# A change to a kernel

A Trainium2 kernel in Tile. Each change is traced through the code before it is run; then its result is given, and at the end why.

## The inputs

From the reference program:

~~~python
D_MODEL = 1024
BATCH = 1
SEQ = 512
DEPTH = 2
M_HEADS = 4
M_HEAD_DIM = 128
M_WIDTH = M_HEADS * M_HEAD_DIM
M_CONV = 4
M_CHUNK = 128
M_INIT = -1e30
ROPE_DIM = 64
ROPE_THETA = 10000.0
S_HEADS = 8
S_HEAD_DIM = ROPE_DIM
S_WIDTH = S_HEADS * S_HEAD_DIM
S_KV_RANK = 256
IDX_HEADS = 4
IDX_DIM = ROPE_DIM
IDX_TOPK_MAX = 256
S_QBLOCK = 64
DA_HEADS = 4
DA_HEAD_DIM = ROPE_DIM
DA_V_DIM = 2 * DA_HEAD_DIM
DA_WIDTH = DA_HEADS * DA_V_DIM
DA_QBLOCK = 128
N_BRANCH = 3
BRANCH_WIDTH = 512
FF_DIM = ((8 * D_MODEL + 3 * 256 - 1) // (3 * 256)) * 256
EPS = 1e-6
_SEG_SIZES = (
    2 * M_WIDTH,
    M_WIDTH,
    M_WIDTH,
    2 * M_HEADS,
    S_WIDTH,
    S_KV_RANK,
    IDX_HEADS * IDX_DIM,
    IDX_DIM,
    IDX_HEADS,
    2 * DA_HEADS * DA_HEAD_DIM,
    2 * DA_HEADS * DA_HEAD_DIM,
    DA_WIDTH,
    N_BRANCH * D_MODEL,
)
IN_COLS = sum(_SEG_SIZES)
EXPAND = 2
D_INNER = EXPAND * D_MODEL
NEG = -1e30
A_WIDTH = D_INNER // 2
POOL_SIZES = (2, 4, 8, 16)
B_GROUPS = 4
def setup_inputs(seed=0):
    out = dict(first_inputs(seed))
    for name, value in second_inputs(seed + 1).items():
        if name != "x":
            out[name + "_2"] = value
    return out
def setup_inputs(seed=0):
    import zlib
    import numpy as np
    out = dict(_drawn_inputs(seed))
    spreads = {}
    factors = {'b_gate': 6.873,
     'mlstm_conv_b': 3.14,
     'mlstm_norm_g': 5.177,
     'dsa_kv_norm_g': 8.0,
     'dsa_q_norm_g': 8.0,
     'dsa_k_norm_g': 8.0,
     'diff_q_norm_g': 4.37,
     'diff_k_norm_g': 4.245,
     'diff_lambda': 4.205,
     'diff_out_norm_g': 3.55,
     'even_norm_2': 7.877,
     'even_pool_scale_2': 8.0,
     'even_bs_2': 8.0,
     'odd_norm_2': 8.0}
    for name, (base, spread) in spreads.items():
        noise = np.random.default_rng([zlib.crc32(name.encode()), seed]).standard_normal(out[name].shape)
        drawn = base * np.exp(spread * noise) if base else spread * noise
        out[name] = __import__('jax').numpy.asarray(drawn.astype(out[name].dtype))
    for name, factor in factors.items():
        out[name] = (out[name] * factor).astype(out[name].dtype)
    return out
~~~

## The kernel

This version passes the check below. Parts that the changes do not touch are left out, as marked.

~~~python
import math
from contextlib import ExitStack
import concourse.bass as bass
import concourse.tile as tile
from concourse import mybir
from concourse._compat import with_exitstack
from concourse.masks import make_identity
FT = mybir.dt.float32
FR = mybir.dt.float32r
AF = mybir.ActivationFunctionType
OP = mybir.AluOpType
AX = mybir.AxisListType
P = 128
D = 1024
T = 512
NT = T // P
KD = D // P
# ... lines 18 to 21 left out
C_MQK, C_MV, C_MO, C_IF, C_SQ, C_CKV, C_IK, C_DQ, C_DK, C_DV, C_G = (
    0, 1024, 1536, 2048, 2056, 2568, 3080, 3148, 3660, 4172, 4684)
SLOTS = 8
NDIL = 3
DILS = (1, 4, 16)
POOLS = (2, 4, 8, 16)
class Net:
    def __init__(self, ctx, tc, ins, out, dumps=None):
        self.tc, self.nc, self.ins, self.out = tc, tc.nc, ins, out
        self.dumps = dumps or {}
        self.n = 0
        pool = lambda name, **kw: ctx.enter_context(tc.tile_pool(name=name, bufs=1, **kw))
        self.cp = pool("cp")
        self.wp = pool("wp")
        self.sp = pool("sp")
        self.tp = pool("tp")
        self.pp = pool("pp", space=bass.MemoryType.PSUM)
        self.dp = pool("dp", space=bass.MemoryType.DRAM)
    def tile(self, pool, shape, tag, bufs, dt=FT):
# ... lines 41 to 51 stand in the diff
        return self.tile(self.tp, (P, n), "small", 40)
    def ps(self, tag="g", shape=(P, T)):
        return self.tile(self.pp, shape, tag, {"g": 4, "s": 2, "t": 2}[tag])
    def dump(self, name, ap):
        if name in self.dumps:
# ... lines 57 to 63 stand in the diff
            lo = self.tile(self.wp, (P, a, b), "wlo", 4, FR)
            f = lambda t: t.rearrange("p a b -> p (a b)")
# ... lines 66 to 68 left out
    def units(self, w, r0, nk, c0, n):
        step = max(1, 1024 // n)
        out = []
        for k in range(0, nk, step):
            kn = min(step, nk - k)
            src = w[r0 + k * P:r0 + (k + kn) * P, c0:c0 + n].rearrange("(k p) n -> p k n", p=P)
            hi, lo = self.unit(src, kn, n)
            out += [(hi[:, j, :], lo[:, j, :]) for j in range(kn)]
        return out
    def gemm(self, x, w, n, evac, side, tail):
        nc = self.nc
        nk = len(w)
        no = NT if side == "A" else n // P
        wide = n if side == "A" else T
        ps = [self.ps("g") for _ in range(no)]
        def step(k, o):
            xh, xl = x[k]
            wh, wl = w[k]
            s = slice(o * P, (o + 1) * P)
            if side == "A":
                ops = ((xh[:, s], wh), (xh[:, s], wl), (xl[:, s], wh))
            else:
                ops = ((wh[:, s], xh), (wh[:, s], xl), (wl[:, s], xh))
            for j, (a, b) in enumerate(ops):
                nc.tensor.matmul(ps[o][:, :wide], a, b, start=(k == 0 and j == 0), stop=(k == nk - 1 and j == 2))
        for k in range(nk - tail):
            for o in range(no):
                step(k, o)
# ... lines 97 to 103 stand in the diff
    def rstd(self, ss, n, count):
        nc = self.nc
        ms = self.small(n)
        nc.vector.tensor_scalar(ms, ss, 1.0 / count, EPS, op0=OP.mult, op1=OP.add)
        r = self.small(n)
# ... lines 109 to 120 stand in the diff
    def transpose4(self, srcs):
        tr = self.ps("t")
        for j, s in enumerate(srcs):
            self.nc.tensor.transpose(tr[:, j * P:(j + 1) * P], s, self.ident)
        return tr
    def setup(self):
        nc, ins = self.nc, self.ins
        cp = self.cp
# ... lines 129 to 132 left out
        self.xd = [ins["x"][0, i * P:(i + 1) * P, :] for i in range(NT)]
# ... lines 134 to 140 stand in the diff
        self.xT = [(self.xh[:, k, :], self.xl[:, k, :]) for k in range(KD)]
        self.master = cp.tile([P, T], FT, name="master")
        nc.gpsimd.memset(self.master, 0.0)
        self.tri = self.master[:, 3 * P:]
        nc.gpsimd.affine_select(self.tri, self.tri, pattern=[[-1, P]], compare_op=OP.is_ge, fill=NEG,
                                base=0, channel_multiplier=1)
# ... lines 147 to 152 left out
        self.last = cp.tile([P, P], FT, name="last")
        nc.gpsimd.memset(self.last, 0.0)
        nc.gpsimd.affine_select(self.last, self.last, pattern=[[0, P]], compare_op=OP.not_equal, fill=1.0,
# ... lines 156 to 163 stand in the diff
        xn = [self.tmp(), self.tmp()]
        ss = self.small(2)
# ... lines 166 to 174 left out
    def norm(self, g1d):
        gb = self.s4((P, D))
        self.bcast_load(gb, g1d)
        for i in range(NT):
            xn = self.normed(i, gb)
            for hf in range(2):
                tr = self.transpose4([xn[hf][:, j * P:(j + 1) * P] for j in range(4)])
                tr3 = tr.rearrange("p (k t) -> p k t", t=P)
                ks, ts = slice(hf * 4, hf * 4 + 4), slice(i * P, (i + 1) * P)
                self.split(self.xh[:, ks, ts], self.xl[:, ks, ts], tr3)
    @staticmethod
    def swapped(ap3):
# ... lines 187 to 210 stand in the diff
        self.bcast_load(g, g1d)
        nc.vector.tensor_mul(c, self.rc, g[:, None, :].to_broadcast([P, NT, 64]))
        for a, b in ((0, 32), (32, 0)):
# ... lines 214 to 221 stand in the diff
    def scores(self, ps, w, q, k, ts):
        nc = self.nc
        nc.tensor.matmul(ps[:, :w], q[0][:, ts], k[0][:, :w], start=True, stop=False)
        nc.tensor.matmul(ps[:, :w], q[0][:, ts], k[1][:, :w], start=False, stop=False)
# ... lines 226 to 232 stand in the diff
        return s
    def probs_T(self, p, w, dst):
        nc = self.nc
        tr = self.ps("t")
        for j in range(w // P):
            nc.tensor.transpose(tr[:, j * P:(j + 1) * P], p[:, j * P:(j + 1) * P], self.ident)
        nc.scalar.copy(dst[:, :w], tr[:, :w])
    def indexer(self, iq, ik, iw):
        nc = self.nc
        bias = [self.tri]
        for i in range(1, NT):
            w = (i + 1) * P
            wk = self.tile(self.tp, (P, w), "tk", 3)
            for h in range(4):
                ps = self.ps("s")
# ... lines 248 to 254 stand in the diff
                else:
                    nc.vector.scalar_tensor_tensor(wk, r[:, :w], iw[:, i, h:h + 1], wk, op0=OP.mult, op1=OP.add)
            dg = wk[:, i * P:w]
            nc.gpsimd.affine_select(dg, dg, pattern=[[-1, P]], compare_op=OP.is_ge, fill=-BIG,
                                    base=0, channel_multiplier=1)
            for _ in range(16):
                m8 = self.small(8)
                nc.vector.max(m8, wk)
                nc.vector.match_replace(wk, m8, wk, -3.4e38)
            nc.vector.tensor_scalar(wk, wk, -3.35e38, NEG, op0=OP.is_gt, op1=OP.mult)
            bias.append(wk)
        return bias
    def dsa(self, q, k, v, bias, yT):
# ... lines 268 to 302 stand in the diff
                pr = []
                for c in range(2):
                    hp = slice(c * 64, c * 64 + 64)
# ... lines 306 to 309 left out
                r = self.small(2)
                nc.vector.reciprocal(r, tot)
# ... lines 312 to 322 stand in the diff
                ss = self.small(1)
                nc.scalar.activation(sq, y[:, i, :], AF.Square, accum_out=ss)
# ... lines 325 to 328 left out
    def lam(self, lam2d, li):
# ... lines 330 to 337 left out
        nc.vector.reduce_sum(s, pr, axis=AX.X)
        nc.scalar.activation(s, s, AF.Exp)
        out = self.tile(self.tp, (P, 1), "lamn", 1)
# ... lines 341 to 347 stand in the diff
        nc.scalar.copy(z[:, 3:3 + T], ps)
        y = self.tmp()
        nc.vector.tensor_scalar(y, z[:, 0:T], cw[:, 0, j:j + 1], cb[:, j:j + 1], op0=OP.mult, op1=OP.add)
        for a in range(1, 4):
# ... lines 352 to 358 stand in the diff
        S = (P, NT, 4)
# ... lines 360 to 362 left out
        nc.scalar.activation(e, a, AF.Exp, scale=-1.0)
# ... lines 364 to 374 left out
        ps = self.ps("t")
        nc.tensor.matmul(ps[:, :16], self.upto, lf.rearrange("p a b -> p (a b)"), start=True, stop=True)
        b = self.tile(self.tp, S, "gb2", 2)
        c = self.tile(self.tp, S, "gb2", 2)
# ... lines 379 to 385 stand in the diff
        nc.vector.memset(mp, NEG)
        C = None
# ... lines 388 to 399 stand in the diff
            nc.vector.reduce_max(mm[:, 0:4], dm, axis=AX.X)
# ... lines 401 to 412 left out
            nc.vector.tensor_scalar(e[:, 12:16], mm[:, 4:8], -1.0, None, op0=OP.mult)
# ... lines 414 to 438 stand in the diff
                    nc.vector.tensor_add(den[:, h:h + 1], den[:, h:h + 1], it[:, P:P + 1])
                else:
# ... lines 441 to 449 stand in the diff
                    else:
                        nc.vector.scalar_tensor_tensor(newC[:, h, :], C[:, h, :], e[:, 4 + h:5 + h], cp[:, :P + 1],
                                                       op0=OP.mult, op1=OP.add)
                sq = self.tile(self.tp, (P, P), "sq", 2)
# ... lines 454 to 462 left out
            r = self.rstd(ss, 4, P)
# ... lines 464 to 470 stand in the diff
            for pr in range(2):
                hi, lo = yT.pairs[pr]
                self.split(hi[:, :, ts], lo[:, :, ts], tr3[:, pr * 2:pr * 2 + 2, :])
    def chunks(self, n):
        out = Chunks()
        for a in range(0, n, 2):
            w = min(2, n - a)
            hi, lo = self.s4((P, w, T), FR), self.s4((P, w, T), FR)
# ... lines 479 to 497 stand in the diff
        w = ins["w_in"][li]
        self.norm(ins["norm_mix_g"][li])
        cgs, sgs = self.lay((P, 4, NT, 64)), self.lay((P, 4, NT, 64))
        cs = {n: self.rope_gains(ins[f"{n}_norm_g"][li], cgs[:, j], sgs[:, j])
              for j, n in enumerate(("dsa_q", "dsa_k", "diff_q", "diff_k"))}
        gkv = self.tile(self.tp, (P, 256), "gkv", 1)
        self.bcast_load(gkv, ins["dsa_kv_norm_g"][li])
        gout = self.tile(self.tp, (P, P), "gout", 1)
        self.bcast_load(gout, ins["diff_out_norm_g"][li])
        lamn, keep = self.lam(ins["diff_lambda"][li], li)
        nc.vector.tensor_scalar(gout, gout, keep, None, op0=OP.mult)
        gm2 = self.tile(self.tp, (P, T), "gm2", 1)
        self.bcast_load(gm2, ins["mlstm_norm_g"][li].rearrange("h d -> (h d)"))
        nc.vector.tensor_scalar(gm2, gm2, 0.5, None, op0=OP.mult)
        ifb = self.tile(self.tp, (P, 8), "ifb", 1)
        self.bcast_load(ifb, ins["mlstm_gate_b"][li])
        bg = self.tile(self.tp, (P, 24), "bg", 1)
        self.columns(ins["b_gate"][li].rearrange("(j p) -> j p", p=P), 24, bg)
        nc.vector.tensor_scalar(bg, bg, 0.5, None, op0=OP.mult)
        cw = self.tile(self.tp, (P, 4, 8), "cw", 1)
        self.columns(ins["mlstm_conv_w"][li].rearrange("a (j p) -> (a j) p", p=P), 32, cw.rearrange("p a j -> p (a j)"))
        cb = self.tile(self.tp, (P, 8), "cb", 1)
        self.columns(ins["mlstm_conv_b"][li].rearrange("(j p) -> j p", p=P), 8, cb)
        ckvT = self.chunks(2)
        iqs = [self.s4((P, 2, T), FR) for _ in range(2)]
        ck_hi, ck_lo = ckvT.pairs[0]
        def evac(i, ps):
            ts = slice(i * P, (i + 1) * P)
            sq = self.tmp()
            ss = self.small(1)
            nc.scalar.activation(sq[:, :256], ps[:, :256], AF.Square, accum_out=ss)
            r = self.rstd(ss, 1, 256)
            nat = self.tmp((P, 4, P))
            nc.vector.scalar_tensor_tensor(nat[:, 0:2, :].rearrange("p a b -> p (a b)"), ps[:, :256], r, gkv,
                                           op0=OP.mult, op1=OP.mult)
            self.rope(nat[:, 2:4, :].rearrange("p a (b d) -> p (a b) d", d=64),
                      ps[:, 256:].rearrange("p (h d) -> p h d", d=64), self.rc[:, i, :], self.rs[:, i, :], 4)
            tr = self.transpose4([nat[:, j, :] for j in range(4)]).rearrange("p (a t) -> p a t", t=P)
            self.split(ck_hi[:, :, ts], ck_lo[:, :, ts], tr[:, 0:2, :])
            for pr in range(2):
                self.split(iqs[pr][:, 0, ts], iqs[pr][:, 1, ts], tr[:, 2 + pr, :])
        self.gemm(self.xT, self.units(w, 0, KD, C_CKV, T), T, evac, "A", KD)
        iks = self.s4((P, 2, T), FR)
        iw = self.tile(self.tp, (P, NT, 4), "iw", 1)
        gt = self.tile(self.tp, (P, NT, 8), "gt", 1)
        uw = self.tile(self.wp, (P, KD, 76), "wraw", 2)
        nc.sync.dma_start(uw[:, :, 0:68], w[:, C_IK:C_IK + 68].rearrange("(k p) n -> p k n", p=P))
        nc.sync.dma_start(uw[:, :, 68:76], w[:, C_IF:C_IF + 8].rearrange("(k p) n -> p k n", p=P))
        uh = self.tile(self.wp, (P, KD, 76), "whi", 4, FR)
        ul = self.tile(self.wp, (P, KD, 76), "wlo", 4, FR)
        self.split(uh, ul, uw)
        def evac(i, ps):
            ts = slice(i * P, (i + 1) * P)
            nat = self.tmp((P, 2, 64))
            self.rope(nat[:, 0:1, :], ps[:, None, 0:64], self.rc[:, i, :], self.rs[:, i, :], 1)
            nc.vector.tensor_copy(nat[:, 1, :], nat[:, 0, :])
            nc.vector.tensor_scalar(iw[:, i, :], ps[:, 64:68], 0.0625, None, op0=OP.mult)
            nc.vector.tensor_add(gt[:, i, :], ps[:, 68:76], ifb)
            tr = self.ps("t")
            nc.tensor.transpose(tr[:, :P], nat.rearrange("p a b -> p (a b)"), self.ident)
# ... lines 558 to 625 stand in the diff
        wg, wd = ins["w_gate_up"][li], ins["w_down"][li]
        for f0, fn in ((0, 12), (12, 10)):
            hT = self.chunks(fn)
            for g0 in range(0, fn, 4):
                gn = min(4, fn - g0)
                sg = [None] * gn
                def evac_g(o, ps):
                    th = self.tmp()
# ... lines 634 to 636 left out
                def evac_u(o, ps):
                    nc.vector.tensor_mul(sg[o], sg[o], ps)
                    self.split(*hT[g0 + o], sg[o])
# ... lines 640 to 646 stand in the diff
        out = self.chunks(KD) if last else None
        for g in range(2):
            th = [None] * 4
# ... lines 650 to 669 left out
    def even(self):
        nc, ins = self.nc, self.ins
        w = ins["even_w_in_2"][0]
        self.norm(ins["even_norm_2"][0])
        A = D
        v = [self.s4((P, A)) for _ in range(NT)]
        for half in range(2):
            def evac(i, ps):
                nc.scalar.copy(v[i][:, half * T:(half + 1) * T], ps)
# ... lines 679 to 685 stand in the diff
        bsb = self.lay((P, 4, P))
        self.bcast_load(bsb.rearrange("p g t -> p (g t)"), ins["even_bs_2"][0].rearrange("g t -> (g t)"))
        psc = self.tile(self.tp, (P, 8), "cb", 1)
        self.columns(ins["even_pool_scale_2"][0].rearrange("(j p) -> j p", p=P), 8, psc)
        inv = self.tile(self.tp, (P, 4, 16), "cw", 1)
# ... lines 691 to 695 left out
        for g in range(2):
            um = [None] * 4
            def evac_u(o, ps):
# ... lines 699 to 705 left out
                nc.vector.tensor_add(um[o].rearrange("p (n t) -> p n t", t=P), mx.rearrange("p (n t) -> p n t", t=P),
# ... lines 707 to 719 stand in the diff
            sg = [None] * 4
            def evac_a(o, ps):
                grp = g * 2 + o // 2
                win = POOLS[grp]
                pad = 16
                a = self.tile(self.tp, (P, T + pad), "pad", 2)
                nc.vector.memset(a[:, :pad], 0.0)
# ... lines 727 to 733 stand in the diff
                    cur, st = nx, st * 2
# ... lines 735 to 756 left out
    def odd(self):
        nc, ins = self.nc, self.ins
        w = ins["odd_w_in_2"][0]
# ... lines 760 to 766 stand in the diff
        offs = (0, 256, 256 + T)
        for sl in range(SLOTS):
            bias = self.lay((P, 256 + 2 * T))
            for g in range(NDIL):
                slope = float(2.0 ** (-8.0 * (g * SLOTS + sl + 1) / (NDIL * SLOTS)))
                c = slice(offs[g], offs[g + 1] if g < 2 else None)
                nc.vector.tensor_scalar(bias[:, c], dist[:, c], -slope / scale, None, op0=OP.mult)
            qk = [[None] * 3, [None] * 3]
            for part in range(2):
                st = [self.s4((P, 2, T), FR) for _ in range(NDIL)]
                def evac(o, ps):
# ... lines 778 to 785 stand in the diff
            sg = self.tmp()
            def evac_gc(o, ps):
# ... lines 788 to 794 stand in the diff
                ss = []
                for g in range(NDIL):
                    j0 = max(0, i - 1) if g == 0 else 0
                    wd = (i + 1 - j0) * P
                    bs = bias[:, (256 - wd if g == 0 else offs[g] + T - wd):(256 if g == 0 else offs[g] + T)]
# ... lines 800 to 816 stand in the diff
                                         start=(g == 0 and j == 0), stop=(g == 2 and j == wd // P - 1))
                t1 = self.small(1)
                nc.vector.reduce_sum(t1, tot, axis=AX.X)
                nc.vector.reciprocal(t1, t1)
                nc.scalar.activation(yn[:, i, :], yp[:, :P], AF.Copy, scale=t1)
# ... lines 822 to 828 stand in the diff
                     cw[:, 0:3, :].rearrange("p a j -> p (a j)"))
        y = self.chunks(8)
        for g in range(2):
# ... lines 832 to 835 left out
            def evac_x(o, ps):
                z = self.tile(self.tp, (P, T + 16), "pad", 2)
# ... lines 838 to 842 left out
                for a in range(1, 3):
                    nc.vector.scalar_tensor_tensor(t, z[:, a:a + T], cw[:, a, j:j + 1], t, op0=OP.mult, op1=OP.add)
# ... lines 845 to 851 stand in the diff
                self.split(*y[g * 4 + o], t)
# ... lines 853 to 856 left out
    def slot_units(self, w, part, sl):
        out = []
        for k in range(0, KD, 2):
            c0 = part * NDIL * D + sl * P
# ... lines 861 to 867 stand in the diff
                hi = self.tile(self.wp, (P, 2, 3 * P), "whi", 4, FR)
# ... lines 869 to 883 left out
class Chunks(list):
# ... lines 885 to 896 stand in the diff
    net.setup()
    for li in range(2):
# ... lines 899 to 914 left out
    dist = [np.where((d0 >= 0) & (d0 <= 128), d0, far)]
# ... lines 916 to 927 left out
def kernel(**inputs):
# ... lines 929 to 934 left out
    arrays, ins = {}, {}
    for n, a in given.items():
        arrays[f"in_{n}_dram"] = a
        ins[n] = nc.dram_tensor(f"in_{n}_dram", a.shape, mybir.dt.from_np(a.dtype), kind="ExternalInput").ap()
# ... lines 939 to 943 left out
~~~

## The check

Each version is built for the chip and then run in the instruction-level simulator with its race detector on. The run must end, and the outputs must be finite and agree with the reference within bounds. A version can fail by a data race, a semaphore race, a deadlock, NaN or inf, wrong values, a read of memory that it has not written, or a refusal by the build. The simulator fills memory that was never written with NaN and refuses most reads of bytes that still belong to an earlier tile. Tile gives a tile its slot at its first write; tiles of one tag take their slots in the order in which the code first writes them, while other ready work may be reordered; a deadlock over slots is found when the kernel is built.

## Change 1, to the kernel above

~~~diff
--- before.py
+++ after.py
@@ -41,11 +41,17 @@
         self.n += 1
         return pool.tile(list(shape), dt, name=f"{tag}_{self.n}", tag=tag, bufs=bufs)
     def s4(self, shape=(P, 2, T), dt=FT):
-        return self.tile(self.sp, shape, "s4", 18, dt)
+        return self.tile(self.sp, shape, "s4", 12, dt)
     def tmp(self, shape=(P, T), dt=FT):
-        return self.tile(self.tp, shape, "tmp", 6, dt)
-    def att(self, shape=(P, T), dt=FT):
-        return self.tile(self.tp, shape, "att", 6, dt)
+        return self.tile(self.tp, shape, "tmp", 7, dt)
+    def att(self, tag, shape=(P, T)):
+        return self.tile(self.tp, shape, f"a{tag}", {"s": 6, "pt": 3, "y": 2}[tag])
+    def ld(self, src, shape=(P, NT, P)):
+        t = self.tile(self.tp, shape, "ld", 5)
+        self.nc.scalar.dma_start(t, src)
+        return t
+    def scratch(self):
+        return self.tile(self.dp, (NT, P, T), "scr", 10)
     def lay(self, shape):
         return self.tile(self.cp, shape, "lay", 2)
     def small(self, n):
@@ -57,7 +63,7 @@
             self.nc.sync.dma_start(self.dumps[name], ap)
     def unit(self, src, a, b):
         nc = self.nc
-        with self.tc.high_priority(offset=400):
+        with self.tc.high_priority(offset=200000):
             raw = self.tile(self.wp, (P, a, b), "wraw", 2)
             nc.sync.dma_start(raw, src)
             hi = self.tile(self.wp, (P, a, b), "whi", 4, FR)
@@ -97,7 +103,8 @@
         for o in range(no):
             for k in range(max(0, nk - tail), nk):
                 step(k, o)
-            evac(o, ps[o])
+            with self.tc.high_priority(offset=100000):
+                evac(o, ps[o])
     def split(self, hi, lo, src):
         self.nc.scalar.activation(hi, src, AF.Copy)
         self.nc.vector.tensor_sub(lo, src, hi.bitcast(FT))
@@ -109,12 +116,12 @@
         nc.gpsimd.tensor_tensor(r, ms, self.nhalf[:, :n], op=OP.pow)
         return r
     def bcast_load(self, dst, src1d):
-        self.nc.gpsimd.dma_start(dst, bass.AP(tensor=src1d.tensor, offset=src1d.offset,
+        self.nc.sync.dma_start(dst, bass.AP(tensor=src1d.tensor, offset=src1d.offset,
                                               ap=[[0, P]] + [list(q) for q in src1d.ap]))
     def columns(self, src2d, rows, dst):
         nc = self.nc
         t = self.tmp((P, P))
-        nc.gpsimd.dma_start(t[:rows, :], src2d)
+        nc.sync.dma_start(t[:rows, :], src2d)
         tr = self.ps("t")
         nc.tensor.transpose(tr[:, :rows], t[:rows, :], self.ident[:rows, :rows])
         nc.vector.tensor_copy(dst, tr[:, :rows])
@@ -134,7 +141,7 @@
         self.x = []
         for i in range(NT):
             t = self.s4((P, D))
-            nc.scalar.dma_start(t, self.xd[i])
+            nc.sync.dma_start(t, self.xd[i])
             self.x.append(t)
         self.xh = cp.tile([P, KD, T], FR, name="xh")
         self.xl = cp.tile([P, KD, T], FR, name="xl")
@@ -156,8 +163,8 @@
                                 base=-(P - 1), channel_multiplier=1)
         self.rc = cp.tile([P, NT, 64], FT, name="rc")
         self.rs = cp.tile([P, NT, 64], FT, name="rs")
-        nc.gpsimd.dma_start(self.rc, ins["rope_c"].rearrange("(i p) d -> p i d", p=P))
-        nc.gpsimd.dma_start(self.rs, ins["rope_s"].rearrange("(i p) d -> p i d", p=P))
+        nc.sync.dma_start(self.rc, ins["rope_c"].rearrange("(i p) d -> p i d", p=P))
+        nc.sync.dma_start(self.rs, ins["rope_s"].rearrange("(i p) d -> p i d", p=P))
     def normed(self, i, gb):
         nc = self.nc
         x = self.x[i]
@@ -187,24 +194,24 @@
         v = ap3.rearrange("p h (t d) -> p h t d", t=2)
         return bass.AP(tensor=v.tensor, offset=v.offset + 32,
                        ap=[list(q) for q in v.ap][:2] + [[-32, 2], [1, 32]])
-    def rope(self, out3, z3, c2, s2, h):
-        nc = self.nc
-        t1 = self.tmp((P, h, 64))
-        t2 = self.tmp((P, h, 64))
-        nc.vector.tensor_mul(t1, z3, c2[:, None, :].to_broadcast([P, h, 64]))
+    def rope(self, out3, z3, c2, s2, h, t2=None):
+        nc = self.nc
+        t2 = self.tmp((P, h, 64)) if t2 is None else t2
         s4 = s2.rearrange("p (o t d) -> p o t d", o=1, t=2).to_broadcast([P, h, 2, 32])
         nc.vector.tensor_mul(t2.rearrange("p h (t d) -> p h t d", t=2), self.swapped(z3), s4)
-        nc.vector.tensor_add(out3, t1, t2)
-    def head_norm_rope(self, ps, out3, c2, s2):
-        nc = self.nc
-        sq = self.tmp()
+        nc.vector.tensor_mul(out3, z3, c2[:, None, :].to_broadcast([P, h, 64]))
+        nc.vector.tensor_add(out3, out3, t2)
+    def head_norm_rope(self, ps, c2, s2):
+        nc = self.nc
+        h3 = lambda t: t.rearrange("p (h d) -> p h d", d=64)
+        sq, zn = self.tmp(), self.tmp()
         nc.scalar.activation(sq, ps, AF.Square)
         ss = self.small(8)
-        nc.vector.reduce_sum(ss, sq.rearrange("p (h d) -> p h d", d=64), axis=AX.X)
+        nc.vector.reduce_sum(ss, h3(sq), axis=AX.X)
         r = self.rstd(ss, 8, 64)
-        zn = self.tmp((P, 8, 64))
-        nc.vector.tensor_mul(zn, ps.rearrange("p (h d) -> p h d", d=64), r[:, :, None].to_broadcast([P, 8, 64]))
-        self.rope(out3, zn, c2, s2, 8)
+        nc.vector.tensor_mul(h3(zn), h3(ps), r[:, :, None].to_broadcast([P, 8, 64]))
+        self.rope(h3(zn), h3(zn), c2, s2, 8, h3(sq))
+        return zn
     def rope_gains(self, g1d, c, s):
         nc = self.nc
         g = self.tile(self.tp, (P, 64), "g64", 2)
@@ -214,8 +221,11 @@
             nc.vector.tensor_mul(s[:, :, a:a + 32], self.rs[:, :, a:a + 32],
                                  g[:, None, b:b + 32].to_broadcast([P, NT, 32]))
         return c, s
-    def pair_stack(self, nat, pair):
-        tr = self.transpose4([nat[i].rearrange("p h d -> p (h d)")[:, pair * P:(pair + 1) * P] for i in range(NT)])
+    def pair_load(self, scr, pair):
+        return self.ld(scr[:, :, pair * P:(pair + 1) * P].rearrange("i p c -> p i c"))
+    def pair_stack(self, scr, pair):
+        nat = self.pair_load(scr, pair)
+        tr = self.transpose4([nat[:, i, :] for i in range(NT)])
         st = self.s4(dt=FR)
         self.split(st[:, 0, :], st[:, 1, :], tr)
         return st
@@ -226,7 +236,7 @@
         nc.tensor.matmul(ps[:, :w], q[1][:, ts], k[0][:, :w], start=False, stop=True)
     def softmax(self, ps, w, bias, scale, total):
         nc = self.nc
-        s = self.att()
+        s = self.att("s")
         m = self.small(1)
         nc.vector.tensor_tensor_reduce(s[:, :w], ps[:, :w], bias, -scale, BIG, op0=OP.add, op1=OP.min, accum_out=m)
         nc.scalar.activation(s[:, :w], s[:, :w], AF.Exp, bias=m, scale=-1.0, accum_out=total)
@@ -248,7 +258,7 @@
                 pr, hp = h // 2, slice((h % 2) * 64, (h % 2) * 64 + 64)
                 self.scores(ps, w, [iq[pr][hp, a, :] for a in range(2)], [ik[hp, a, :] for a in range(2)],
                             slice(i * P, (i + 1) * P))
-                r = self.att()
+                r = self.att("s")
                 nc.scalar.activation(r[:, :w], ps[:, :w], AF.Relu)
                 if h == 0:
                     nc.vector.tensor_scalar(wk, r[:, :w], iw[:, i, 0:1], 0.0, op0=OP.mult, op1=OP.add)
@@ -268,35 +278,34 @@
         nc = self.nc
         for pair in range(4):
             qs, ks = self.pair_stack(q, pair), self.pair_stack(k, pair)
-            y = self.att((P, NT, P))
+            vn = self.pair_load(v, pair)
+            y = self.att("y", (P, NT, P))
             for i in range(NT):
                 w = (i + 1) * P
-                tot = self.small(2)
-                yp = self.ps("s")
                 for c in range(2):
                     hp = slice(c * 64, c * 64 + 64)
                     ps = self.ps("s")
                     self.scores(ps, w, [qs[hp, a, :] for a in range(2)], [ks[hp, a, :] for a in range(2)],
                                 slice(i * P, (i + 1) * P))
-                    p = self.softmax(ps, w, bias[i], 0.125, tot[:, c:c + 1])
-                    pt = self.att()
+                    tot = self.small(1)
+                    p = self.softmax(ps, w, bias[i], 0.125, tot)
+                    pt = self.att("pt")
                     self.probs_T(p, w, pt)
-                    h = pair * 2 + c
+                    yp = self.ps("t")
                     for j in range(i + 1):
-                        nc.tensor.matmul(yp[:, c * 64:c * 64 + 64], pt[:, j * P:(j + 1) * P], v[j][:, h, :],
+                        nc.tensor.matmul(yp[:, :64], pt[:, j * P:(j + 1) * P], vn[:, j, hp],
                                          start=(j == 0), stop=(j == i))
-                r = self.small(2)
-                nc.vector.reciprocal(r, tot)
-                nc.vector.tensor_mul(y[:, i, :].rearrange("p (c d) -> p c d", d=64),
-                                     yp[:, :P].rearrange("p (c d) -> p c d", d=64),
-                                     r[:, :, None].to_broadcast([P, 2, 64]))
+                    r = self.small(1)
+                    nc.vector.reciprocal(r, tot)
+                    nc.scalar.activation(y[:, i, hp], yp[:, :64], AF.Copy, scale=r)
             tr = self.transpose4([y[:, i, :] for i in range(NT)])
             self.split(yT[pair][0], yT[pair][1], tr)
     def diff(self, q, k, v, lamn, gout, yT):
         nc = self.nc
         for h in range(4):
             qs, ks = self.pair_stack(q, h), self.pair_stack(k, h)
-            y = self.att((P, NT, P))
+            vn = self.pair_load(v, h)
+            y = self.att("y", (P, NT, P))
             for i in range(NT):
                 w = (i + 1) * P
                 tot = self.small(2)
@@ -312,11 +321,11 @@
                 kap = self.small(1)
                 nc.vector.tensor_scalar(kap, r[:, 1:2], tot[:, 0:1], lamn, op0=OP.mult, op1=OP.mult)
                 nc.vector.scalar_tensor_tensor(pr[0][:, :w], pr[1][:, :w], kap, pr[0][:, :w], op0=OP.mult, op1=OP.add)
-                pt = self.att()
+                pt = self.att("pt")
                 self.probs_T(pr[0], w, pt)
-                yp = self.ps("s")
+                yp = self.ps("t")
                 for j in range(i + 1):
-                    nc.tensor.matmul(yp[:, :P], pt[:, j * P:(j + 1) * P], v[j][:, h * P:(h + 1) * P],
+                    nc.tensor.matmul(yp[:, :P], pt[:, j * P:(j + 1) * P], vn[:, j, :],
                                      start=(j == 0), stop=(j == i))
                 nc.scalar.activation(y[:, i, :], yp[:, :P], AF.Copy, scale=r[:, 0:1])
                 sq = self.tile(self.tp, (P, P), "sq", 2)
@@ -341,7 +350,7 @@
         nc.vector.tensor_sub(out, s[:, 1:2], s[:, 0:1])
         nc.vector.tensor_scalar(out, out, -init, None, op0=OP.add)
         return out, 1.0 - init
-    def conv_silu(self, ps, cw, cb, j, dst):
+    def conv_silu(self, ps, cw, cb, j):
         nc = self.nc
         z = self.tile(self.tp, (P, T + 16), "pad", 2)
         nc.vector.memset(z[:, :3], 0.0)
@@ -352,7 +361,8 @@
             nc.vector.scalar_tensor_tensor(y, z[:, a:a + T], cw[:, a, j:j + 1], y, op0=OP.mult, op1=OP.add)
         th = self.tmp()
         nc.scalar.activation(th, y, AF.Tanh, scale=0.5)
-        nc.vector.scalar_tensor_tensor(dst, th, 1.0, y, op0=OP.add, op1=OP.mult)
+        nc.vector.scalar_tensor_tensor(th, th, 1.0, y, op0=OP.add, op1=OP.mult)
+        return th
     def gates_if(self, gt):
         nc = self.nc
         f = gt[:, :, 4:8]
@@ -379,7 +389,7 @@
         nc.vector.tensor_copy(b, ps[:, :16].rearrange("p (a b) -> p a b", b=4))
         nc.vector.tensor_sub(c, gt[:, :, 0:4], b)
         return c, b
-    def mlstm(self, q, k, kn, v, og, c, b, yT):
+    def mlstm(self, q, k, v, og, c, b, yT):
         nc = self.nc
         dh = P ** -0.5
         mp = self.small(4)
@@ -388,12 +398,19 @@
         for n in range(NT):
             ts = slice(n * P, (n + 1) * P)
             cn, bn = c[:, n, :], b[:, n, :]
-            dg = self.att((P, 4, P))
+            qn, kT = (self.ld(a[:, :, ts].rearrange("h p t -> p h t")) for a in (q, k))
+            vn = self.ld(v[n], (P, T))
+            on = self.ld(og[n], (P, T))
+            if n < NT - 1:
+                tr = self.transpose4([kT[:, h, :] for h in range(4)])
+                kn = self.att("s", (P, 4, P))
+                nc.scalar.copy(kn.rearrange("p h d -> p (h d)"), tr)
+            dg = self.att("pt", (P, 4, P))
             nc.vector.tensor_mul(dg, self.ident[:, None, :].to_broadcast([P, 4, P]),
                                  cn[:, :, None].to_broadcast([P, 4, P]))
             cb = self.ps("s")
             nc.tensor.matmul(cb, self.ones, dg.rearrange("p h s -> p (h s)"), start=True, stop=True)
-            dm = self.att((P, 4, P))
+            dm = self.att("s", (P, 4, P))
             nc.vector.tensor_add(dm, cb.rearrange("p (h s) -> p h s", s=P),
                                  self.tri[:, None, :].to_broadcast([P, 4, P]))
             mm = self.small(8)
@@ -414,25 +431,25 @@
             nc.scalar.activation(e, e, AF.Exp)
             den = self.small(4)
             ss = self.small(4)
-            y = self.att((P, 4, P))
+            y = self.att("y", (P, 4, P))
             for h in range(4):
                 nc.scalar.activation(dm[:, h, :], dm[:, h, :], AF.Exp, bias=nm[:, h:h + 1])
                 sp = self.ps("s")
-                nc.tensor.matmul(sp[:, :P], q[:, h, ts], k[:, h, ts], start=True, stop=True)
+                nc.tensor.matmul(sp[:, :P], qn[:, h, :], kT[:, h, :], start=True, stop=True)
                 nc.vector.scalar_tensor_tensor(dm[:, h, :], sp[:, :P], 0.25 * dh, dm[:, h, :], op0=OP.mult, op1=OP.mult,
                                                accum_out=den[:, h:h + 1])
             tr = self.transpose4([dm[:, h, :] for h in range(4)])
-            wt = self.att()
+            wt = self.att("pt")
             nc.scalar.copy(wt, tr)
             if n < NT - 1:
-                newC = self.tile(self.tp, (P, 4, P + 1), "tk", 3)
+                newC = self.tile(self.tp, (P, 4, P + 1), "mc", 2)
             for h in range(4):
                 hs = slice(h * P, (h + 1) * P)
                 num = self.ps("s")
-                nc.tensor.matmul(num[:, :P], wt[:, hs], v[n][:, hs], start=True, stop=True)
+                nc.tensor.matmul(num[:, :P], wt[:, hs], vn[:, hs], start=True, stop=True)
                 if n > 0:
                     qc = self.ps("s")
-                    nc.tensor.matmul(qc[:, :P + 1], q[:, h, ts], C[:, h, :], start=True, stop=True)
+                    nc.tensor.matmul(qc[:, :P + 1], qn[:, h, :], C[:, h, :], start=True, stop=True)
                     it = self.tile(self.tp, (P, P + 1), "inter", 2)
                     nc.scalar.activation(it, qc[:, :P + 1], AF.Copy, scale=e[:, 8 + h:9 + h])
                     nc.vector.tensor_add(y[:, h, :], num[:, :P], it[:, :P])
@@ -441,9 +458,9 @@
                     nc.vector.tensor_copy(y[:, h, :], num[:, :P])
                 if n < NT - 1:
                     kw = self.tile(self.tp, (P, P), "kw", 2)
-                    nc.vector.tensor_scalar(kw, kn[h][:, n, :], e[:, h:h + 1], 0.25 * dh, op0=OP.mult, op1=OP.mult)
+                    nc.vector.tensor_scalar(kw, kn[:, h, :], e[:, h:h + 1], 0.25 * dh, op0=OP.mult, op1=OP.mult)
                     cp = self.ps("t")
-                    nc.tensor.matmul(cp[:, :P], kw, v[n][:, hs], start=True, stop=True)
+                    nc.tensor.matmul(cp[:, :P], kw, vn[:, hs], start=True, stop=True)
                     nc.tensor.matmul(cp[:, P:P + 1], kw, self.ones[:, 0:1], start=True, stop=True)
                     if n == 0:
                         nc.vector.tensor_copy(newC[:, h, :], cp[:, :P + 1])
@@ -464,7 +481,7 @@
             f = self.small(4)
             nc.vector.tensor_mul(f, r, rd)
             for h in range(4):
-                nc.vector.scalar_tensor_tensor(y[:, h, :], y[:, h, :], f[:, h:h + 1], og[n][:, h * P:(h + 1) * P],
+                nc.vector.scalar_tensor_tensor(y[:, h, :], y[:, h, :], f[:, h:h + 1], on[:, h * P:(h + 1) * P],
                                                op0=OP.mult, op1=OP.mult)
             tr = self.transpose4([y[:, h, :] for h in range(4)])
             tr3 = tr.rearrange("p (h t) -> p h t", t=P)
@@ -479,19 +496,19 @@
             out.pairs.append((hi, lo))
             out += [(hi[:, j, :], lo[:, j, :]) for j in range(w)]
         return out
-    def project(self, src, w, r0, scale):
+    def project(self, src, w, r0, scale, keep=True):
         nc = self.nc
         n = len(src)
         old = self.xd
         self.xd = [self.tile(self.dp, (P, D), "xd", 8) for _ in range(NT)]
-        self.x = [self.s4((P, D)) for _ in range(NT)]
+        self.x = [self.s4((P, D)) for _ in range(NT)] if keep else None
         for half in range(2):
             c = slice(half * T, (half + 1) * T)
             def evac(i, ps):
-                t = self.x[i][:, c]
-                nc.scalar.dma_start(t, old[i][:, c])
+                t = self.x[i][:, c] if keep else self.tmp()
+                nc.sync.dma_start(t, old[i][:, c])
                 nc.vector.scalar_tensor_tensor(t, ps, scale, t, op0=OP.mult, op1=OP.add)
-                nc.scalar.dma_start(self.xd[i][:, c], t)
+                nc.sync.dma_start(self.xd[i][:, c], t)
             self.gemm(src, self.units(w, r0, n, half * T, T), T, evac, "A", 4)
     def layer(self, li):
         nc, ins = self.nc, self.ins
@@ -558,68 +575,62 @@
             self.split(iks[:, 0, ts], iks[:, 1, ts], tr[:, :P])
         self.gemm(self.xT, [(uh[:, k, :], ul[:, k, :]) for k in range(KD)], 76, evac, "A", KD)
         def heads(name):
-            nat = [self.s4((P, 2, 8, 64)) for _ in range(2)]
-            nat = [nat[i // 2][:, i % 2] for i in range(NT)]
+            scr = self.scratch()
             def evac(i, ps):
-                self.head_norm_rope(ps, nat[i], cs[name][0][:, i, :], cs[name][1][:, i, :])
-            return nat, evac
+                nc.sync.dma_start(scr[i], self.head_norm_rope(ps, cs[name][0][:, i, :], cs[name][1][:, i, :]))
+            return scr, evac
         def plain():
-            nat = [self.s4((P, 2, T)) for _ in range(2)]
-            nat = [nat[i // 2][:, i % 2] for i in range(NT)]
+            scr = self.scratch()
             def evac(i, ps):
-                nc.scalar.copy(nat[i], ps)
-            return nat, evac
-        q, ev = heads("dsa_q")
-        self.gemm(self.xT, self.units(w, 0, KD, C_SQ, T), T, ev, "A", 4)
-        bias = self.indexer(iqs, iks, iw)
+                nat = self.tmp()
+                nc.scalar.copy(nat, ps)
+                nc.sync.dma_start(scr[i], nat)
+            return scr, evac
+        def convs(part):
+            scr = self.scratch()
+            def evac(o, ps):
+                nc.sync.dma_start(scr[o], self.conv_silu(ps, cw, cb, part * 4 + o))
+            return scr, evac
+        def out_gate():
+            scr = self.scratch()
+            def evac(i, ps):
+                og = self.tmp()
+                nc.scalar.activation(og, ps, AF.Tanh, scale=0.5)
+                nc.vector.scalar_tensor_tensor(og, og, 1.0, gm2, op0=OP.add, op1=OP.mult)
+                nc.sync.dma_start(scr[i], og)
+            return scr, evac
+        def segment(col, made, side="A"):
+            scr, ev = made
+            self.gemm(self.xT, self.units(w, 0, KD, col, T), T, ev, side, 4)
+            return scr
         wkv = ins["dsa_w_kv_up"][li]
-        k, ev = heads("dsa_k")
-        self.gemm(ckvT, self.units(wkv, 0, 2, 0, T), T, ev, "A", 2)
-        v, ev = plain()
-        self.gemm(ckvT, self.units(wkv, 0, 2, T, T), T, ev, "A", 2)
-        v = [t.rearrange("p (h d) -> p h d", d=64) for t in v]
-        self.acc = [None] * KD
-        yb = self.chunks(4)
-        self.dsa(q, k, v, bias, yb)
-        self.dump(f"yb{li}", yb.pairs[0][0].bitcast(FT))
-        q, ev = heads("diff_q")
-        self.gemm(self.xT, self.units(w, 0, KD, C_DQ, T), T, ev, "A", 4)
-        k, ev = heads("diff_k")
-        self.gemm(self.xT, self.units(w, 0, KD, C_DK, T), T, ev, "A", 4)
-        v, ev = plain()
-        self.gemm(self.xT, self.units(w, 0, KD, C_DV, T), T, ev, "A", 4)
-        self.branch(li, 1, yb, bg)
+        dq = segment(C_DQ, heads("diff_q"))
+        dk = segment(C_DK, heads("diff_k"))
+        dv = segment(C_DV, plain())
         yc = self.chunks(4)
-        self.diff(q, k, v, lamn, gout, yc)
+        self.diff(dq, dk, dv, lamn, gout, yc)
         self.dump(f"yc{li}", yc.pairs[0][0].bitcast(FT))
-        mq = [self.s4((P, 2, T)) for _ in range(2)]
-        mk = [self.s4((P, 2, T)) for _ in range(2)]
-        kn = [self.s4((P, 2, NT, P)) for _ in range(2)]
-        def evac_qk(part):
-            def evac(o, ps):
-                dst = (mq, mk)[part][o // 2][:, o % 2, :]
-                self.conv_silu(ps, cw, cb, part * 4 + o, dst)
-                if part:
-                    tr = self.transpose4([dst[:, n * P:(n + 1) * P] for n in range(NT)])
-                    nc.scalar.copy(kn[o // 2][:, o % 2].rearrange("p a b -> p (a b)"), tr)
-            return evac
-        self.gemm(self.xT, self.units(w, 0, KD, C_MQK, T), T, evac_qk(0), "B", 4)
-        self.gemm(self.xT, self.units(w, 0, KD, C_MQK + T, T), T, evac_qk(1), "B", 4)
-        v, ev = plain()
-        self.gemm(self.xT, self.units(w, 0, KD, C_MV, T), T, ev, "A", 4)
-        og = [self.s4((P, 2, T)) for _ in range(2)]
-        og = [og[i // 2][:, i % 2] for i in range(NT)]
-        def evac(i, ps):
-            nc.scalar.activation(og[i], ps, AF.Tanh, scale=0.5)
-            nc.vector.scalar_tensor_tensor(og[i], og[i], 1.0, gm2, op0=OP.add, op1=OP.mult)
-        self.gemm(self.xT, self.units(w, 0, KD, C_MO, T), T, evac, "A", 4)
-        self.branch(li, 2, yc, bg)
+        mq = segment(C_MQK, convs(0), "B")
+        mk = segment(C_MQK + T, convs(1), "B")
+        mv = segment(C_MV, plain())
+        og = segment(C_MO, out_gate())
         ya = self.chunks(4)
         c, b = self.gates_if(gt)
-        sel = lambda t, h: t[h // 2][:, h % 2, :]
-        self.mlstm(HeadSel(mq), HeadSel(mk), [kn[h // 2][:, h % 2] for h in range(4)], v, og, c, b, ya)
+        self.mlstm(mq, mk, mv, og, c, b, ya)
         self.dump(f"ya{li}", ya.pairs[0][0].bitcast(FT))
-        mT = self.branch(li, 0, ya, bg, last=True)
+        sq = segment(C_SQ, heads("dsa_q"))
+        sk, ev = heads("dsa_k")
+        self.gemm(ckvT, self.units(wkv, 0, 2, 0, T), T, ev, "A", 2)
+        sv, ev = plain()
+        self.gemm(ckvT, self.units(wkv, 0, 2, T, T), T, ev, "A", 2)
+        self.acc = [None] * KD
+        bias = self.indexer(iqs, iks, iw)
+        self.branch(li, 2, yc, bg)
+        yb = self.chunks(4)
+        self.dsa(sq, sk, sv, bias, yb)
+        self.dump(f"yb{li}", yb.pairs[0][0].bitcast(FT))
+        self.branch(li, 0, ya, bg)
+        mT = self.branch(li, 1, yb, bg, last=True)
         self.project(mT, ins["w_out"][li], 0, 0.5)
         self.dump(f"xm{li}", self.x[0])
         self.norm(ins["norm_ffn_g"][li])
@@ -640,7 +651,7 @@
                 col = (f0 + g0) * P
                 self.gemm(self.xT, self.units(wg, 0, KD, col, gn * P), gn * P, evac_g, "B", 8 if g0 == f0 == 0 else 4)
                 self.gemm(self.xT, self.units(wg, 0, KD, FF + col, gn * P), gn * P, evac_u, "B", 4)
-            self.project(hT, wd, f0 * P, 0.5)
+            self.project(hT, wd, f0 * P, 0.5, keep=f0 > 0)
         self.dump(f"x{li}", self.x[0])
     def branch(self, li, br, y, bg, last=False):
         nc, ins = self.nc, self.ins
@@ -679,7 +690,7 @@
             self.gemm(self.xT, self.units(w, 0, KD, 3 * A + half * T, T), T, evac, "A", KD if half == 0 else 4)
         wst = self.lay((P, 4, P))
         wsr = self.tmp((P, 4, P))
-        nc.gpsimd.dma_start(wsr, ins["even_ws_2"][0].rearrange("g t s -> t g s"))
+        nc.sync.dma_start(wsr, ins["even_ws_2"][0].rearrange("g t s -> t g s"))
         nc.gpsimd.affine_select(wsr, wsr, pattern=[[0, 4], [-1, P]], compare_op=OP.is_ge, fill=0.0,
                                 base=0, channel_multiplier=1)
         nc.scalar.copy(wst.rearrange("p g t -> p (g t)"), self.transpose4([wsr[:, g, :] for g in range(4)]))
@@ -707,13 +718,13 @@
                                      bsb[:, grp:grp + 1, :].to_broadcast([P, NT, P]))
                 nc.vector.tensor_mul(um[o], um[o], ps)
             def evac_g(o, ps):
-                t = self.att()
+                t = self.att("s")
                 silu2(t, ps)
                 nc.vector.tensor_mul(t, t, um[o])
                 self.split(*y[g * 4 + o], t)
             self.gemm(self.xT, self.units(w, 0, KD, 2 * A + g * T, T), T, evac_u, "B", 4)
             self.gemm(self.xT, self.units(w, 0, KD, 4 * A + g * T, T), T, evac_g, "B", 4)
-        self.project(y, ins["even_w_out_2"][0], D, 0.5)
+        self.project(y, ins["even_w_out_2"][0], D, 0.5, keep=False)
         y = self.chunks(8)
         for g in range(2):
             pooled = self.chunks(4)
@@ -727,7 +738,7 @@
                 nc.scalar.copy(a[:, pad:], ps)
                 cur, st = a, 1
                 while st < win:
-                    nx = self.att((P, T + pad))
+                    nx = self.tmp((P, T + pad))
                     if 2 * st < win:
                         nc.vector.memset(nx[:, :pad], 0.0)
                     nc.vector.tensor_add(nx[:, pad:], cur[:, pad:], cur[:, pad - st:pad - st + T])
@@ -760,7 +771,7 @@
         self.norm(ins["odd_norm_2"][0])
         scale = P ** -0.5
         dist = self.lay((P, 256 + 2 * T))
-        nc.gpsimd.dma_start(dist, ins["dist"])
+        nc.sync.dma_start(dist, ins["dist"])
         o1 = 3 * NDIL * D
         wo = ins["odd_w_out_2"][0]
         y = self.chunks(8)
@@ -778,8 +789,7 @@
                     self.split(st[o][:, 0, :], st[o][:, 1, :], ps)
                     qk[part][o] = st[o]
                 self.gemm(self.xT, self.slot_units(w, part, sl), 3 * P, evac, "B", 8 if sl == part == 0 else 4)
-            v = [self.s4((P, 2, 3, P)) for _ in range(2)]
-            v = [v[i // 2][:, i % 2] for i in range(NT)]
+            v = [self.tile(self.tp, (P, NDIL, P), "ld", 5) for _ in range(NT)]
             def evac_v(i, ps):
                 nc.scalar.copy(v[i].rearrange("p g d -> p (g d)"), ps[:, :3 * P])
             self.gemm(self.xT, self.slot_units(w, 2, sl), 3 * P, evac_v, "A", 4)
@@ -788,7 +798,7 @@
                 nc.scalar.activation(sg, ps, AF.Tanh, scale=0.5)
                 nc.vector.scalar_tensor_tensor(sg, sg, 1.0, ps, op0=OP.add, op1=OP.mult)
             self.gemm(self.xT, self.units(w, 0, KD, o1 + sl * P, P), P, evac_gc, "B", 4)
-            yn = self.att((P, NT, P))
+            yn = self.att("y", (P, NT, P))
             for i in range(NT):
                 ts = slice(i * P, (i + 1) * P)
                 mins = self.small(3)
@@ -800,17 +810,17 @@
                     ps = self.ps("s")
                     kk = [qk[1][g][:, a, j0 * P:] for a in range(2)]
                     self.scores(ps, wd, [qk[0][g][:, a, :] for a in range(2)], kk, ts)
-                    s = self.att()
+                    s = self.att("s")
                     nc.vector.tensor_tensor_reduce(s[:, :wd], ps[:, :wd], bs, -scale, BIG, op0=OP.add, op1=OP.min,
                                                    accum_out=mins[:, g:g + 1])
                     ss.append((s, wd, j0))
                 m = self.small(1)
                 nc.vector.tensor_reduce(m, mins, axis=AX.X, op=OP.min)
                 tot = self.small(3)
-                yp = self.ps("s")
+                yp = self.ps("t")
                 for g, (s, wd, j0) in enumerate(ss):
                     nc.scalar.activation(s[:, :wd], s[:, :wd], AF.Exp, bias=m, scale=-1.0, accum_out=tot[:, g:g + 1])
-                    pt = self.att()
+                    pt = self.att("pt")
                     self.probs_T(s, wd, pt)
                     for j in range(wd // P):
                         nc.tensor.matmul(yp[:, :P], pt[:, j * P:(j + 1) * P], v[j0 + j][:, g, :],
@@ -822,7 +832,7 @@
             tr = self.transpose4([yn[:, i, :] for i in range(NT)])
             nc.vector.tensor_mul(sg, sg, tr)
             self.split(*y[sl], sg)
-        self.project(y, wo, 0, 0.5)
+        self.project(y, wo, 0, 0.5, keep=False)
         o2 = o1 + D
         cw = self.tile(self.tp, (P, 4, 8), "cw", 1)
         self.columns(ins["odd_conv_w_2"][0].rearrange("a (j p) -> (a j) p", p=P), 24,
@@ -845,7 +855,7 @@
             def evac_b(o, ps):
                 nc.vector.tensor_mul(ct[o], ct[o], ps)
             def evac_g(o, ps):
-                t = self.att()
+                t = self.att("s")
                 nc.scalar.activation(t, ps, AF.Tanh, scale=0.5)
                 nc.vector.scalar_tensor_tensor(t, t, 1.0, ps, op0=OP.add, op1=OP.mult)
                 nc.vector.tensor_mul(t, t, ct[o])
@@ -861,7 +871,7 @@
             src = w[k * P:(k + 2) * P, part * NDIL * D:(part + 1) * NDIL * D]
             src = src.rearrange("(k p) (g c) -> p k g c", p=P, c=D)[:, :, :, sl * P:(sl + 1) * P]
             nc = self.nc
-            with self.tc.high_priority(offset=400):
+            with self.tc.high_priority(offset=200000):
                 raw = self.tile(self.wp, (P, 2, 3, P), "wraw", 2)
                 for kk in range(2):
                     nc.sync.dma_start(raw[:, kk], src[:, kk])
@@ -885,12 +895,6 @@
     def __init__(self):
         super().__init__()
         self.pairs = []
-class HeadSel:
-    def __init__(self, tiles):
-        self.tiles = tiles
-    def __getitem__(self, ix):
-        _, h, ts = ix
-        return self.tiles[h // 2][:, h % 2, ts]
 @with_exitstack
 def network(ctx: ExitStack, tc: tile.TileContext, ins, out, dumps=None):
     net = Net(ctx, tc, ins, out, dumps)
~~~

### Trace

1. Hunks in order:
   - `s4` goes from 18 to 12 slots and `tmp` from 6 to 7. `att` splits into `as` 6, `apt` 3 and `ay` 2. `ld` (5, SBUF) and `scr` (10, DRAM) are new.
   - `unit` and `slot_units` priority offset becomes 200000, and the gemm evacuations run at 100000.
   - Several loads move to `nc.sync`, in `bcast_load`, `columns`, `setup`, `even` and `odd`.
   - `rope` and `head_norm_rope` now work in place; `pair_load` and `pair_stack` read DRAM scratch.
   - `dsa`, `diff` and `mlstm` read reloaded tiles, `yp` moves to PSUM tag `t`, and `newC` moves to tag `mc` (2).
   - `project` gains `keep`, and `self.x` is `None` when it is false.
   - `layer` is reordered: diff, mlstm, then dsa, with the branches late.
   - `even` and `odd` change tags, with `v` in `odd` on `ld`; `HeadSel` is removed.

2. In-place `rope`. Does `out3 = z3` destroy data too early? `t2` is written from `self.swapped(z3)` first. Then `tensor_mul(out3, z3, ...)` is elementwise at identical positions, and then `t2` is added. `t2` is `h3(sq)`, whose sums were already reduced into `ss`. The order of these reads closes this.

3. Scratch layouts. `scr` is (NT, P, T). `pair_load` takes `[:, :, pair*P:...]` rearranged to `p i c`, so `ld` is (P, 4, 128) and `nat[:, i, :]` is token block i. For `mlstm`, `scr[o]` is head o with features on partitions, and `a[:, :, ts]` gives (p, h, t). `qn[:, h, :]` is feature by token, as `q[:, h, ts]` was. `kn` is the transpose of each `kT` head, giving token by feature. All four `scr[i]` are written by the evacuations before the loads, and tracked dependencies order them. The values agree.

4. PSUM. `yp` in `t` sits beside `tr` of `probs_T`, also `t`, with 2 slots. In `diff`, `tr` is released after `nc.scalar.copy`, and `yp` comes after it. In `odd`, `yp` stays open over g = 0, 1, 2 while each `probs_T` takes the other `t` slot, so two slots suffice. In `dsa`, `yp` is now per c and uses columns 0 to 63, with `start=(j == 0)`. Two live tiles do not share a bank. This closes.

5. Operands. `nc.scalar.activation(y[:, i, hp], yp[:, :64], AF.Copy, scale=r)` reads PSUM and writes SBUF with a [P,1] scale; the Trainium skill lists ScalarE as reading PSUM at element alignment, and as taking per-partition scales. The new DMAs touch only SBUF and DRAM, never PSUM. Legal.

6. `ld` with 5 slots. `mlstm` holds qn, kT, vn and on, which is 4. `diff` and `dsa` hold vn plus at most two transient loads. `odd` holds 4 tiles of (P, 3, P), and the fifth slot serves the next slot's first `v`, the rest following releases. This closes.

7. `tmp` with 7 slots. In `evac_a` the chain for win 16 makes nx four times, each needing only the previous one. Tile size grows to 528*4 = 2112 bytes. `head_norm_rope` uses two. Nothing visible exceeds 7.

8. SBUF space. `s4` frees 6*4096 = 24576 bytes. Growth is tmp 14784-12288 = 2496, att 22528-12672 = 9856, ld 10240 and mc about 4160. The net is about +2 KB. Several allocations sit in left-out lines, so the total cannot be formed.

9. `s4` demand, middle of a layer. `chunks(2)` makes one pair, so 2 tiles; `iqs` takes 2 and `iks` 1, giving 5. `yc = self.chunks(4)` takes 4, giving 9. `qs` and `ks` in `diff` bring it to 11, which fits. Then `mlstm` writes `ya`, 4 more: 5 + 4 + 4 = 13 against 12. Could something be released first? `ckvT` is last read by the `dsa_k` and `dsa_kv` gemms, which stand after `mlstm`; raised evacuation priority might move them forward. In code order their `small` tiles follow those of `mlstm`, so this is suspect but leans on scheduling.

10. `s4` demand in the mixing projection. `mT` is `chunks(KD)`, 4 pairs and so 8 tiles, and `self.x` takes 4, which makes exactly 12. Earlier `x` tiles were last read by `norm`. It fits.

11. `s4` demand in the FFN, first trip (f0=0, fn=12). `hT` is 6 pairs, 12 tiles, and `keep=f0 > 0` is False, so evacuations use `tmp`. This is exactly 12, provided `x` from the mixing projection is released after the norm, which it is. The first project reads `old[i]` from DRAM.

12. Second trip (f0=12, fn=10). `hT = self.chunks(10)` loops a = 0, 2, 4, 6, 8, giving five (hi, lo) pairs and 10 tiles of 4096 bytes. `keep` is True, so `self.x = [self.s4((P, D)) for _ in range(NT)]` adds 4: 14 against 12.
   - half = 0: the gemm reads all of `hT`. Evacuation 0 first writes x[0] by `nc.sync.dma_start(t, old[i][:, c])` and takes slot 11. Evacuation 1 takes slot 12. Evacuation 2 needs a slot for x[2].
   - Who could give one? x[0] and x[1] are written again in half 1 and then read. Every `hT` pair is read again by the half 1 gemm, since `src` is the same.

13. Can half 1 finish first, by reordering? It needs four `g` PSUM tiles. Half 0 held all 4; evacuations 0 and 1 release two, so half 1 can start ps[0] and ps[1] only. The cycle closes whatever the priorities. With 18 slots, 14 fitted.

14. Weighing. Steps 2 to 7 show no wrong value or illegal operand. Step 12 gives a slot cycle certain on every schedule, and step 9 offers a possible earlier one of the same kind. Both would be found when the kernel is built, before any simulated value. The forecast is a deadlock over `s4` slots.

Verdict before the run: it deadlocks (chance of passing: 4 in 100).

### Result

The version deadlocked.

~~~text
DeadlockException: Deadlock detected!
Tile lay_1897_8507 (needed by I-8511, InstTensorTensor from kernel.py::219) is waiting for a slot of tag 'lay' of pool 'cp' (bufs=2); all of that tag's slots are held by lay_38_218, lay_39_219.
Tile g64_1901_8519 (needed by I-8520, InstDMACopy from kernel.py::119) is waiting for a slot of tag 'g64' of pool 'tp' (bufs=2); all of that tag's slots are held by g64_1899_8509, g64_1900_8514.
Tile pad_2404_10350 (needed by I-10351, InstMemset from kernel.py::356) is waiting for a slot of tag 'pad' of pool 'tp' (bufs=2); all of that tag's slots are held by pad_2398_10302, pad_2401_10326.
Tile g_870_3331 (needed by I-3335, InstMatmult from kernel.py::99) is waiting for a slot of tag 'g' of pool 'pp' (bufs=4); all of that tag's slots are held by g_842_3168, g_843_3169, g_844_3170, g_845_3171.
Tile wraw_1001_3837 (needed by I-3838, InstDMACopy from kernel.py::68) is waiting for a slot of tag 'wraw' of pool 'wp' (bufs=2); all of that tag's slots are held by wraw_987_3717, wraw_990_3723.
Tile whi_988_3719 (needed by I-3721, InstActivation from kernel.py::72) is waiting for a slot of tag 'whi' of pool 'wp' (bufs=4); all of that tag's slots are held by whi_868_3327, whi_896_3418, whi_982_3707, whi_985_3713.
Tile s4_625_2551 (needed by I-2715, InstTensorTensor from kernel.py::110) is waiting for a slot of tag 's4' of pool 'sp' (bufs=12); all of that tag's slots are held by s4_109_503, s4_226_1160, s4_227_1161, s4_228_1162, s4_229_1163, s4_61_279, s4_622_2548, s4_623_2549, s4_624_2550, s4_62_280, s4_63_281, s4_64_282.
Tile s_752_2914 (needed by I-2915, InstMatmult from kernel.py::438) is waiting for a slot of tag 's' of pool 'pp' (bufs=2); all of that tag's slots are held by s_741_2886, s_751_2910.
Tile t_738_2877 (needed by I-2878, InstMatmult from kernel.py::131) is waiting for a slot of tag 't' of pool 'pp' (bufs=2); all of that tag's slots are held by t_680_2707, t_733_2860.
[cut]
~~~

## Trying a fix

Step 9 found it: s4_61 to s4_64, s4_109, s4_226 to s4_229 and s4_622 to s4_624 hold all 12 slots; s4_625, the last tile of ya, is the thirteenth. Step 12's FFN and the last slot of odd (8 for y, 6 for qk) need 14.

~~~diff
--- before.py
+++ after.py
@@ -42,11 +42,11 @@
         return pool.tile(list(shape), dt, name=f"{tag}_{self.n}", tag=tag, bufs=bufs)
     def s4(self, shape=(P, 2, T), dt=FT):
-        return self.tile(self.sp, shape, "s4", 12, dt)
+        return self.tile(self.sp, shape, "s4", 14, dt)
     def tmp(self, shape=(P, T), dt=FT):
         return self.tile(self.tp, shape, "tmp", 7, dt)
     def att(self, tag, shape=(P, T)):
-        return self.tile(self.tp, shape, f"a{tag}", {"s": 6, "pt": 3, "y": 2}[tag])
+        return self.tile(self.tp, shape, f"a{tag}", {"s": 3, "pt": 2, "y": 1}[tag])
     def ld(self, src, shape=(P, NT, P)):
-        t = self.tile(self.tp, shape, "ld", 5)
+        t = self.tile(self.tp, shape, "ld", 4)
         self.nc.scalar.dma_start(t, src)
         return t
@@ -790,5 +790,5 @@
                     qk[part][o] = st[o]
                 self.gemm(self.xT, self.slot_units(w, part, sl), 3 * P, evac, "B", 8 if sl == part == 0 else 4)
-            v = [self.tile(self.tp, (P, NDIL, P), "ld", 5) for _ in range(NT)]
+            v = [self.tile(self.tp, (P, NDIL, P), "ld", 4) for _ in range(NT)]
             def evac_v(i, ps):
                 nc.scalar.copy(v[i].rearrange("p g d -> p (g d)"), ps[:, :3 * P])
~~~

Fourteen s4 slots cover 13 in mlstm and 14 in the FFN and odd. The 8192 added bytes are paid by tags cut to their live counts: as 3, apt 2, ay 1, ld 4. By printed shapes the total is about 2000 bytes below the passing version. The likely remaining risk is left-out code: self.acc in branch may also hold s4 slots, and evac_a now draws on tmp. Chance of passing: 70 in 100.

The patched version passed the check.

The check confirms that the reported stall is gone and no other follows; the patched version was not run on a chip. The patch cures the fault but restores two of the six slots cut from `s4`, and it takes three slots from `as` and one each from `apt`, `ay` and `ld`. "cut to their live counts" is false for `apt`: one tile is live at a time, so 2 leaves a spare. The `self.acc` risk was a guess at left-out lines.

## Why change 1 failed

By the check's stated rule, a slot is taken at first write, in code order within a tag. Raised priority therefore cannot free `ckvT`, `iqs` or `iks` early. The indexer's `s` tiles come behind those of `mlstm`. The `ckvT` gemms need `g` tiles behind those of the `dsa_q` gemm, whose evacuations need `small` tiles behind those of `mlstm`.

Before the change, 18 slots and earlier `ckvT` gemms and indexer protected these lines.

On a chip. The build stops while the instructions are being ordered, so no program exists and nothing reaches a chip.

The trace in hindsight. The forecast of a deadlock over `s4` was right, but it was put first on a later cause. Step 9 counted the reported 13 against 12, then called it "suspect but leans on scheduling"; tag order makes it certain, and the readers of `iqs` and `iks` also stood behind `mlstm`, which it did not say. Step 14 is false in "offers a possible earlier one": the earlier one is the one reported. Step 12's 10+4 = 14 is sound arithmetic, not run separately; the patched version just holds it. No step counted the `s4` tiles of `odd`, where 8 `y` tiles and 6 `st` tiles make 14 at the last head. Steps 7 and 8 rested partly on left-out lines.

To carry over. When a change cuts a tag's slots or reorders phases, list at each first write the tiles of that tag that still await a later reader. If they fill the slots, check whether one of them can be released without tiles, of whatever tag, that are queued behind the blocked phase.
